# A change to a kernel

A Trainium2 kernel in Tile. Each change is traced through the code before it is run; then its result is given, and at the end why.

## The inputs

From the reference program:

~~~python
D_MODEL = 1024
BATCH = 1
SEQ = 1024
DEPTH = 1
SSM_GROUP = 16
SSM_WIDTH = D_MODEL // 2
SSM_GROUPS = SSM_WIDTH // SSM_GROUP
SSM_STATE = 64
CONV_WIDTH = D_MODEL
CONV_K = 3
D_FF = 4 * D_MODEL
NORM_EPS = 1e-6
DT_MIN = 1e-3
DT_MAX = 1e-1
SPLIT_SIZES = (SSM_WIDTH, CONV_WIDTH, CONV_WIDTH, CONV_WIDTH, D_MODEL, D_MODEL)
IN_COLS = sum(SPLIT_SIZES)
SPLIT_POINTS = tuple(int(v) for v in np.cumsum(SPLIT_SIZES)[:-1])
kernel_name = "hybrid_s5_shortconv_gated_block"
~~~

The reference program's inputs, by name, type and shape:

~~~text
x: float32 [1, 1024, 1024]
norm_mix_g: float32 [1, 1024]
w_in: float32 [1, 1024, 5632]
b_in: float32 [1, 5632]
lam_re: float32 [1, 32, 64]
lam_im: float32 [1, 32, 64]
log_dt: float32 [1, 32]
ssm_b_re: float32 [1, 32, 64, 16]
ssm_b_im: float32 [1, 32, 64, 16]
ssm_c_re: float32 [1, 32, 16, 64]
ssm_c_im: float32 [1, 32, 16, 64]
ssm_d: float32 [1, 512]
w_glu_a: float32 [1, 512, 1024]
w_glu_b: float32 [1, 512, 1024]
conv_w: float32 [1, 3, 1024]
conv_b: float32 [1, 1024]
w_conv_out: float32 [1, 1024, 1024]
w_out: float32 [1, 1024, 1024]
norm_mlp_g: float32 [1, 1024]
w_ff1: float32 [1, 1024, 4096]
w_ff2: float32 [1, 4096, 1024]
norm_final_g: float32 [1024]
~~~

## The kernel

This version passes the check below. Parts that the changes do not touch are left out, as marked.

~~~python
import math
from contextlib import ExitStack
import concourse.bass as bass
import concourse.tile as tile
from concourse import mybir
from concourse._compat import with_exitstack
from concourse.masks import make_identity
F32 = mybir.dt.float32
F32R = mybir.dt.float32r
I32 = mybir.dt.int32
AF = mybir.ActivationFunctionType
ALU = mybir.AluOpType
P = 128
D = 1024
S = 1024
HALF = 512
EPS = 1e-6
MAGIC = 12582912.0
NQ = 16
CH = 4
NC = S // CH
DFF = 4096
N_PLAIN = 4
N_GROUP = (32 - N_PLAIN) // 2
LAST = 256
PREPARE = 20.0
N_WARM = 9
BESIDE = {"u": 0.4, "val": 0.62, "cg": 0.25, "bg": 0.38, "co": 0.28, "gs": 0.5, "gc": 0.5, "glu": 0.3}
C_LRE, C_LIM, C_LDT, C_DSK, C_BIN, C_G1, C_G2, C_GF, C_CW, C_CB = 0, 16, 32, 48, 64, 108, 116, 124, 132, 156
N_PAR = 164
@with_exitstack
def block_kernel(ctx, tc, x_t, par, ssm, w_u, win, wco, wglu, wo, w1, w2, out):
    nc = tc.nc
    V, A, G, T = nc.vector, nc.scalar, nc.gpsimd, nc.tensor
    cpool = ctx.enter_context(tc.tile_pool(name="cpool", bufs=1))
    wpool = ctx.enter_context(tc.tile_pool(name="wpool", bufs=6))
    tpool = ctx.enter_context(tc.tile_pool(name="tpool", bufs=6))
    apool = ctx.enter_context(tc.tile_pool(name="apool", bufs=34))
    psum_ctx = ctx.enter_context(ExitStack())
    psum = psum_ctx.enter_context(tc.tile_pool(name="psum", bufs=8, space=bass.MemoryType.PSUM))
    def unit(name, dt=F32):
        return apool.tile([P, S], dt, tag="u", name=name)
    def half(name, dt=F32):
        return tpool.tile([P, HALF], dt, tag="t", name=name)
    def bank(name):
        return psum.tile([P, HALF], F32, tag="b", name=name)
    HS = [slice(0, HALF), slice(HALF, S)]
    pt = cpool.tile([P, N_PAR], F32, name="pt")
    ident = cpool.tile([P, P], F32, name="ident")
    ones32 = cpool.tile([P, P], F32, name="ones32")
    mhalf = cpool.tile([P, P], F32R, name="mhalf")
    def col(c):
        return pt[:, c:c + 1]
    stream = []
    raws, parts = {}, {}
    def w_load(n):
        if n < len(stream) and n not in raws:
            r = wpool.tile([P, 8, P], F32, tag="w", name=f"wr{n}")
            nc.sync.dma_start(r, stream[n])
            raws[n] = r
    def w_split(n):
        if n < len(stream):
            r = raws.pop(n)
            hi = wpool.tile([P, 8, P], F32R, tag="w", name=f"wh{n}")
            lo = wpool.tile([P, 8, P], F32R, tag="w", name=f"wl{n}")
            A.activation(hi, r, AF.Copy)
            V.tensor_sub(lo, r, hi.bitcast(F32))
            parts[n] = (hi, lo)
    beside = []
    clock = {"pe": 0.0, "credit": 0.0, "job": None}
    def start(gen):
        beside.append([gen, 0.0])
    def draw():
        moved = True
        while moved and clock["credit"] > 0:
            moved = False
            for item in list(beside):
                if item[1] > clock["pe"] or clock["credit"] <= 0:
                    continue
                moved = True
                took = next(item[0], None)
                if took is None:
                    beside.remove(item)
                elif took < 0:
                    item[1] = clock["pe"] - took
                else:
                    clock["credit"] -= took
        clock["credit"] = min(clock["credit"], 1.0)
    def drain():
        while beside:
            clock["pe"] += 1.0
            clock["credit"] = 1.0
            draw()
    def products(ps, w, idx, xs, cols, start=True, stop=True):
        wh, wl = w
        n = len(idx)
        for i, (j, (xh, xl)) in enumerate(zip(idx, xs)):
            T.matmul(ps, wh[:, j, :], xh[:, cols], start=start and i == 0, stop=False)
            T.matmul(ps, wh[:, j, :], xl[:, cols], start=False, stop=False)
            T.matmul(ps, wl[:, j, :], xh[:, cols], start=False, stop=stop and i == n - 1)
            t = 3 * 0.216 * (cols.stop - cols.start) / HALF
            clock["pe"] += t
            clock["credit"] += BESIDE.get(clock["job"], 0.0) * t
            if i % 4 == 3 or i == n - 1:
                draw()
# ... lines 106 to 154 left out
    spool = cvs.enter_context(tc.tile_pool(name="spool", bufs=1))
    swork = cvs.enter_context(tc.tile_pool(name="swork", bufs=12))
    xg = []
    sq = unit("sq")
    def add_square(k):
        if k == 0:
            A.activation(sq, xr[k], AF.Square)
        else:
            A.activation(xr[k], xr[k], AF.Square)
            V.tensor_add(sq, sq, xr[k])
    for k in range(8):
        xh, xl = unit(f"xh{k}", F32R), unit(f"xl{k}", F32R)
# ... lines 167 to 179 left out
    U = [None] * 4
    ut = [None] * 4
    def evac_u(b, ps):
        ut[b] = unit(f"ut{b}")
        for h in range(2):
            V.tensor_mul(ut[b][:, HS[h]], ps[h], rstd[:, HS[h]])
# ... lines 186 to 201 left out
    def sp(name, w=NQ):
        if name not in names:
            if name in ("th", "tl", "mags"):
                names[name] = spool.tile([P, w], F32, name=f"sp_{name}")
            else:
                o = scratch["used"]
                scratch["used"] = o + w
                names[name] = scratch["t"][:, o:o + w]
        return names[name]
    bc_raw = spool.tile([P, 4, NQ, 16], F32, name="bc_raw")
    bbr = spool.tile([P, NQ, 16], F32, name="bbr")
    bbi = spool.tile([P, NQ, 16], F32, name="bbi")
    asc_r = spool.tile([P, NQ, 5], F32, name="asc_r")
    asc_i = spool.tile([P, NQ, 5], F32, name="asc_i")
    dsc_r = spool.tile([P, NQ, 4], F32, name="dsc_r")
    dsc_i = spool.tile([P, NQ, 4], F32, name="dsc_i")
    iota = spool.tile([P, NC], F32, name="iota")
    Bk = spool.tile([P, 2, 2, P], F32, name="Bk")
    Vk2 = [spool.tile([P, 2, 2, 160], F32, name=f"Vk{i}") for i in range(2)]
    Mk2 = [spool.tile([P, 2, P], F32, name=f"Mk{i}") for i in range(2)]
    WT = spool.tile([P, 2, 2, P], F32, name="WT")
    def rint(dst, src):
        V.tensor_scalar(dst, src, MAGIC, MAGIC, op0=ALU.add, op1=ALU.subtract)
    class E:
        tensor_scalar = G.tensor_scalar
        tensor_copy = G.tensor_copy
        def scalar_tensor_tensor(out, a, scalar, b, op0, op1):
            t = sp("product", 2 * NQ)[:, :out.shape[1]]
            G.tensor_scalar(t, a, scalar, None, op0=op0)
            G.tensor_tensor(out, t, b, op=op1)
        def tensor_mul(out, a, b):
            G.tensor_tensor(out, a, b, op=ALU.mult)
        def tensor_add(out, a, b):
            G.tensor_tensor(out, a, b, op=ALU.add)
        def tensor_sub(out, a, b):
            G.tensor_tensor(out, a, b, op=ALU.subtract)
        def rint(out, a):
            G.tensor_scalar(out, a, MAGIC, MAGIC, op0=ALU.add, op1=ALU.subtract)
    def exp_into(dst, src, w, nm):
        x, k, r, p, k1 = (sp(f"e{nm}{i}", w) for i in range(5))
        i1, i2 = (sp(f"e{nm}{i}", w).bitcast(I32) for i in (5, 6))
# ... lines 243 to 260 left out
        ii = unit("iota_i").bitcast(I32)[:, :NC]
        G.iota(ii, pattern=[[1, NC]], base=0, channel_multiplier=0)
# ... lines 263 to 266 left out
        den, t3 = sp("den"), sp("t3")
# ... lines 268 to 280 left out
        t1, t2 = sp("t1"), sp("t2")
# ... lines 282 to 314 left out
        E.tensor_scalar(t1, k, 0.25, None, op0=ALU.mult)
        E.rint(t1, t1)
        E.scalar_tensor_tensor(m, t1, -4.0, k, op0=ALU.mult, op1=ALU.add)
        E.tensor_scalar(t1, m, 0.0, 2.0, op0=ALU.max, op1=ALU.mult)
# ... lines 319 to 374 left out
        E.tensor_scalar(t2, rh, c2l, None, op0=ALU.mult)
        E.scalar_tensor_tensor(t2, rl, 2.0 / math.pi, t2, op0=ALU.mult, op1=ALU.add)
        E.tensor_scalar(t1, rh, c2h, None, op0=ALU.mult)
# ... lines 378 to 383 left out
    def sh(name):
        return swork.tile([P, HALF], F32, tag="sh", name=name)
    def u_of(qq):
        return U[qq // 4][:, qq % 4, :]
# ... lines 388 to 423 left out
        V.tensor_scalar(f, a1, 0.25, None, op0=ALU.add)
# ... lines 425 to 429 left out
        A.activation(sn, a1, AF.Sin, scale=two_pi)
        A.activation(cs, f, AF.Sin, scale=two_pi)
# ... lines 432 to 469 left out
        yr, t2 = sh(f"yr{s}"), sh(f"t2{s}")
# ... lines 471 to 479 left out
        py = bank(f"psy{s}")
# ... lines 481 to 506 left out
    ssm_params()
    def inv_rms(ps, sums, nm):
        w = sums[0].shape[-1]
        n = w // P
# ... lines 511 to 522 left out
        V.scalar_tensor_tensor(y, z, 3.0, y, op0=ALU.subtract, op1=ALU.mult)
# ... lines 524 to 533 left out
        hi = t[:, 32:32 + n].bitcast(F32R)
# ... lines 535 to 537 left out
        for i, src in enumerate((hi.bitcast(F32), z)):
# ... lines 539 to 545 left out
        yield
        for i, d in enumerate(ds):
            T.matmul(ps, mhalf, d, start=i == 0, stop=i == 1)
        yield
    ps0 = [[bank(f"ps0_{e}_{h}") for h in range(2)] for e in range(3)]
    psr = [bank(f"psr{h}") for h in range(2)]
    rstd = unit("rstd")
    for i in range(N_WARM):
        T.matmul(psr[i % 2], mhalf, warm, start=True, stop=True)
    for k in range(8):
        xh, xl = xg[k]
        (wr, wh, wl), o = w0[k]
        if k == 6:
            steps = [inv_rms(psr[h], [sq[:, HS[h]]], f"r{h}") for h in range(2)]
            for g in steps:
                next(g)
        if k == 7:
            for h in range(2):
                next(steps[h])
                A.activation(rstd[:, HS[h]], psr[h], AF.Copy)
        for h in range(2):
            for e in range(3):
                wc = slice(o + e * P, o + (e + 1) * P)
                c = HS[h]
                T.matmul(ps0[e][h], wh[:, wc], xh[:, c], start=k == 0, stop=False)
                T.matmul(ps0[e][h], wh[:, wc], xl[:, c], start=False, stop=False)
                T.matmul(ps0[e][h], wl[:, wc], xh[:, c], start=False, stop=k == 7)
    w_split(0)
    w_load(2)
# ... lines 575 to 577 left out
    def ssm_z():
        for b in range(4):
            zt = late.tile([P, S], F32, tag="l", name=f"zt{b}")
            zv = zt.rearrange("p (c j) -> p j c", j=CH)
            for q in range(4):
                for j in range(CH):
                    o, i = zv[32 * q:32 * q + 32, j, :], U[b][32 * j:32 * j + 32, q, :]
                    if (q + j) % 2:
                        A.activation(o, i, AF.Copy, scale=0.5)
                    else:
                        V.tensor_scalar(o, i, 0.5, None, op0=ALU.mult)
                yield 0.4
            zh = late.tile([P, S], F32R, tag="l", name=f"zh{b}")
            zl = late.tile([P, S], F32R, tag="l", name=f"zl{b}")
            yield -2.0
            A.activation(zh, zt, AF.Copy)
            yield -2.0
            V.tensor_sub(zl, zt, zh.bitcast(F32))
# ... lines 596 to 598 left out
    Y = [None] * 8
    gs = [None] * 8
    merged = [None] * 8
    cur = {}
    late = None
    h = [None] * 8
    wo_w = []
    dram = ctx.enter_context(tc.tile_pool(name="dram", bufs=1, space=bass.MemoryType.DRAM))
    hd = [dram.tile([P, S], F32, tag=f"hd{i}", name=f"hd{i}") for i in range(8)]
    h2d = [dram.tile([P, S], F32, tag=f"h2d{i}", name=f"h2d{i}") for i in range(DFF // P)]
    def load_x(i):
        h[i] = late.tile([P, S], F32, tag="l", name=f"h{i}")
        nc.sync.dma_start(h[i], x_t[i * P:(i + 1) * P, :])
    def wtile(nm):
        return wpool.tile([P, 8, P], F32R, tag="w", name=nm)
    def raw_load(src, nm):
        r = wpool.tile([P, 8, P], F32, tag="w", name=f"r{nm}")
        nc.sync.dma_start(r, src)
        return r
    def cut(r, nm, mk):
        hi, lo = mk(f"h{nm}"), mk(f"l{nm}")
        A.activation(hi, r, AF.Copy)
        V.tensor_sub(lo, r, hi.bitcast(F32))
        return hi, lo
    wo_raw = {}
    def wo_load(i):
        if i < 8:
            r = unit(f"rwo{i}").rearrange("p (k m) -> p k m", k=8)
            nc.sync.dma_start(r, wo[i])
            wo_raw[i] = r
    def wo_cut(i):
        if i < 8:
            mk = lambda nm: unit(nm, F32R).rearrange("p (k m) -> p k m", k=8)
            wo_w.append(cut(wo_raw.pop(i), f"wo{i}", mk))
    def in_proj(n):
        ps = [bank(f"ps{n}_{i}") for i in range(2)]
        for i in range(2):
            products(ps[i], parts[n], range(8), xg, HS[i])
        return ps
    for n in range(n_main):
        job = order[n]
        k, i = job[0], job[1]
        clock["job"] = k
# ... lines 642 to 644 left out
        w = parts.get(n)
        if k == "glu" and i >= 2:
            wo_load(i - 2)
            if i > 2:
# ... lines 649 to 652 left out
        if k == "gs" and i == 1:
            drain()
            cvs.close()
            late = ctx.enter_context(tc.tile_pool(name="late", bufs=12))
            start(ssm_z())
        if k == "glu" and i == 0:
            drain()
        if k in base:
            ps = in_proj(n)
        elif k == "co":
            ps = []
            for ii in range(4):
                for hh in range(2):
                    p = bank(f"pc{n}_{ii}_{hh}")
                    products(p, w, [2 * ii, 2 * ii + 1], vg[2 * i:2 * i + 2], HS[hh])
                    o = 4 * job[2] + ii
                    if i == 0:
                        if hh == 0:
                            Y[o] = unit(f"Y{o}")
                        A.activation(Y[o][:, HS[hh]], p, AF.Copy)
                    else:
                        V.tensor_add(Y[o][:, HS[hh]], p, Y[o][:, HS[hh]])
        elif k == "glu":
            ps = []
            for hh in range(2):
                for ab in (1, 0):
                    p = bank(f"pg{n}_{ab}_{hh}")
                    products(p, w, range(4 * ab, 4 * ab + 4), zz, HS[hh])
                    ps.append(p)
        if k == "u":
            evac_u(i, ps)
            start(cut_u())
            start(ssm_step(0))
        elif k == "val":
            cur["v"] = []
            for hh in range(2):
                t, t2 = half(f"v1_{n}_{hh}"), half(f"v2_{n}_{hh}")
                V.tensor_mul(t, ps[hh], rstd[:, HS[hh]])
                A.activation(t2, t, AF.Identity, bias=col(C_BIN + base[k] + i))
                cur["v"].append(t2)
        elif k == "cg":
            vp = spool.tile([P, S + 2], F32, tag="vp", name=f"vp{i}")
# ... lines 695 to 727 left out
        elif k in ("gs", "gc"):
# ... lines 729 to 756 left out
    r2 = unit("r2")
    def wo_half(hh, after):
        c = HS[hh]
        for i in range(8):
            if hh == 0:
                wo_load(i + 6)
                wo_cut(i + 5)
            p = bank(f"pw{hh}_{i}")
            products(p, wo_w[i], range(8), merged, c)
            V.tensor_add(h[i][:, c], p, h[i][:, c])
            nc.gpsimd.dma_start(hd[i][:, c], h[i][:, c])
            if i == 0:
                A.activation(ssum[:, c], h[i][:, c], AF.Square)
            else:
                t = half(f"sq{hh}_{i}")
                A.activation(t, h[i][:, c], AF.Square)
                V.tensor_add(ssum[:, c], ssum[:, c], t)
            after(i)
    def rms_steps(hh):
        c = HS[hh]
        p = bank(f"pr2{hh}")
        g = inv_rms(p, [ssum[:, c]], f"n{hh}")
        next(g)
        yield
        next(g)
        A.activation(r2[:, c], p, AF.Copy)
        yield
    xop = {}
    def put(name, kb, src):
        if (name, kb // 2) not in xop:
            xop[name, kb // 2] = [unit(f"x{q}{name}{kb // 2}", F32R) for q in "hl"]
        o = slice((kb % 2) * HALF, (kb % 2 + 1) * HALF)
        hi, lo = (t[:, o] for t in xop[name, kb // 2])
        A.activation(hi, src, AF.Copy)
        low.append((lo, src, hi))
        lows(2)
    low = []
    def lows(keep=0):
        while len(low) > keep:
            lo, src, hi = low.pop(0)
            V.tensor_sub(lo, src, hi.bitcast(F32))
    def operand(name, kb):
        o = slice((kb % 2) * HALF, (kb % 2 + 1) * HALF)
        return [t[:, o] for t in xop[name, kb // 2]]
    def normed(k, hh):
        c = HS[hh]
        V.scalar_tensor_tensor(h[k][:, c], h[k][:, c], col(C_G2 + k), r2[:, c], op0=ALU.mult, op1=ALU.mult)
        put(f"B{1 + k // 4}{1 + hh}", k % 4, h[k][:, c])
    rms = {}
    def during_second(i):
        if i == 0:
            rms[0] = rms_steps(0)
            next(rms[0])
        elif i == 1:
            next(rms[0])
        elif i < 6:
            for k in ((0, 1), (4, 5), (2, 3), (6, 7))[i - 2]:
                normed(k, 0)
            if i == 5:
                lows()
        if i >= 4:
            plain_cut(i - 4)
    plain_w = []
    def plain_cut(i):
        if i < N_PLAIN and len(plain_w) == i:
            mk = wtile if i < 2 else lambda nm: unit(nm, F32R).rearrange("p (k m) -> p k m", k=8)
            plain_w.append(cut(raw_load(w1[i], f"p{i}"), f"p{i}", mk))
    def square_out(b, hh, r):
        f = half(f"f{b}_{hh}")
        V.tensor_mul(f, r, r)
        nc.gpsimd.dma_start(h2d[b][:, HS[hh]], f)
    def plain(b, hh, beside=None, mid=None):
        p = bank(f"pp{b}_{hh}")
        wh, wl = plain_w[b]
        for i, k in enumerate((0, 1, 4, 5, 2, 3, 6, 7)):
            xh, xl = operand(f"B{1 + k // 4}{1 + hh}", k % 4)
            T.matmul(p, wh[:, k, :], xh, start=i == 0, stop=False)
            T.matmul(p, wh[:, k, :], xl, start=False, stop=False)
            T.matmul(p, wl[:, k, :], xh, start=False, stop=i == 7)
            if i == 3 and mid:
                mid()
        if beside:
            beside()
        r = half(f"r{b}_{hh}")
        A.activation(r, p, AF.Relu)
        square_out(b, hh, r)
    wo_half(0, lambda i: None)
    wo_half(1, during_second)
    def ltile(nm, dt):
        return late.tile([P, S], dt, tag="l", name=nm).rearrange("p (a k m) -> p a k m", a=2, k=4)
    def utile(nm, dt):
        return unit(nm, dt).rearrange("p (a k m) -> p a k m", a=2, k=4)
    gw = {}
    def group_load(g):
        if g < N_GROUP:
            rs = []
            for j in range(2):
                r = wpool.tile([P, 8, P], F32, tag="w", name=f"g{g}_{j}")
                nc.sync.dma_start(r, w1[N_PLAIN + 2 * g + j])
                rs.append(r.rearrange("p (a k) m -> p a k m", a=2))
            gw[g] = {"raw": rs}
    def group_steps(g):
        if g >= N_GROUP:
            return
        (r0, r1), w = gw[g]["raw"], gw[g]
        def hi_of(nm, mk, src, n=2):
            hi = mk(f"gh{nm}{g}", F32R)
            A.activation(hi[:, :n], src, AF.Copy)
            return hi
        def lo_of(nm, mk, src, hi, n=2):
            lo = mk(f"gl{nm}{g}", F32R)
            V.tensor_sub(lo[:, :n], src, hi[:, :n].bitcast(F32))
            return lo
        t1 = utile(f"gs1_{g}", F32)
        V.tensor_add(t1[:, 0], r1[:, 0], r1[:, 1])
        V.tensor_add(t1[:, 1], t1[:, 0], r0[:, 0])
        h0 = hi_of("0", ltile, r0)
        yield
        h1 = hi_of("1", utile, t1)
        l0 = lo_of("0", ltile, r0, h0)
        w["P1"], w["P2"] = ((h0[:, i], l0[:, i]) for i in range(2))
        yield
        t2 = ltile(f"gs2_{g}", F32)
        V.tensor_add(t2[:, 0], t1[:, 1], r0[:, 1])
        V.tensor_add(t2[:, 1], r0[:, 0], r1[:, 0])
        l1 = lo_of("1", utile, t1, h1)
        w["P5"], w["P6"] = ((h1[:, i], l1[:, i]) for i in range(2))
        yield
        h2_ = hi_of("2", ltile, t2)
        yield
        l2 = lo_of("2", ltile, t2, h2_)
        w["P3"], w["P7"] = ((h2_[:, i], l2[:, i]) for i in range(2))
        h3 = hi_of("3", ltile, r1[:, 1:], 1)
        yield
        l3 = lo_of("3", ltile, r1[:, 1:], h3, 1)
        w["P4"] = (h3[:, 0], l3[:, 0])
    X_OF = {"P1": "B11", "P2": "B21", "P3": "B22", "P4": "t4", "P5": "t1", "P6": "n2", "P7": "t3"}
    def chain(p, g, name, first):
        wh, wl = gw[g][name]
        for kb in range(4):
            xh, xl = operand(X_OF[name], kb)
            T.matmul(p, wh[:, kb, :], xh, start=first and kb == 0, stop=False, skip_group_check=True)
            T.matmul(p, wh[:, kb, :], xl, start=False, stop=False, skip_group_check=True)
            T.matmul(p, wl[:, kb, :], xh, start=False, stop=kb == 3, skip_group_check=True)
    def sum_steps():
        for kb in range(4):
            t = half(f"t1_{kb}")
            V.tensor_sub(t, h[kb][:, HS[0]], h[kb][:, HS[1]])
            put("t1", kb, t)
            yield
        for kb in range(4):
            b11, b12 = (h[kb][:, HS[i]] for i in range(2))
            V.tensor_sub(b12, b12, h[kb + 4][:, HS[1]])
            V.tensor_sub(b11, b11, b12)
            put("n2", kb, b11)
            yield
        for kb in range(4):
            put("t3", kb, h[kb][:, HS[1]])
            b21 = h[kb + 4][:, HS[0]]
            V.tensor_sub(b21, b21, h[kb][:, HS[0]])
            put("t4", kb, b21)
            yield
        lows()
        yield
    sums = sum_steps()
    def some(n, *ks):
        def f():
            for k in ks:
                normed(k, 1)
            if ks and n:
                lows()
            for _ in range(n):
                next(sums, None)
        return f
    def rms_first():
        rms[1] = rms_steps(1)
        next(rms[1])
    def group_first():
        for _ in range(3):
            next(prep)
    group_load(0)
    prep = group_steps(0)
    plain(0, 0, group_first, rms_first)
    plain(1, 0, some(0, 0, 1, 4, 5), lambda: next(rms[1]))
    plain(2, 0, some(0, 2, 3, 6, 7))
    lows()
    plain(3, 0, some(3))
    plain(2, 1, some(3))
    plain(3, 1, some(2))
    group_load(1)
    plain(0, 1, some(2))
    seeds = [bank(f"seed{i}") for i in range(2)]
    for s in seeds:
        T.matmul(s, mhalf, operand("B11", 0)[0], start=True, stop=True)
    plain(1, 1, some(1))
    for _ in sums:
        pass
    prep0 = prep
    def finish_c21(g):
        r = half(f"r21_{g}")
        A.activation(r, seeds[g % 2], AF.Relu)
        square_out(N_PLAIN + 2 * g + 1, 0, r)
    def relu_square_out(b, hh, t):
        V.scalar_tensor_tensor(t, t, 0.0, t, op0=ALU.max, op1=ALU.mult)
        nc.gpsimd.dma_start(h2d[b][:, HS[hh]], t)
    n_slab = DFF // (4 * P)
    slab = {}
    raw2 = {}
    w2p = {}
    def slab_load(s):
        for c in range(4):
            t = unit(f"hr{s}_{c}")
            nc.sync.dma_start(t, h2d[4 * s + c])
            raw2[s, c] = t
    def slab_cut(s, c):
        t = raw2.pop((s, c))
        hi, lo = unit(f"fh{s}_{c}", F32R), unit(f"fl{s}_{c}", F32R)
        A.activation(hi, t, AF.Copy)
        V.tensor_sub(lo, t, hi.bitcast(F32))
        slab.setdefault(s, []).append((hi, lo))
    def w2_cut(n, mk):
        w2p[n] = cut(raw_load(w2[n], f"w2_{n}"), f"w2_{n}", mk)
    for g in range(N_GROUP):
        last_g = g == N_GROUP - 1
        b0 = N_PLAIN + 2 * g
        group_load(g + 2)
        if g == 0:
            for _ in prep0:
                pass
        prep = group_steps(g + 1)
        seed = seeds[g % 2]
        pa, pe = bank(f"pa{g}"), bank(f"pe{g}")
        chain(pa, g, "P1", True)
        A.activation(seed, pa, AF.Copy, scale=-1.0)
        next(prep, None)
        if g:
            chain(seeds[(g - 1) % 2], g - 1, "P4", False)
            finish_c21(g - 1)
        chain(pe, g, "P5", True)
        sv = late.tile([P, S], F32, tag="l", name=f"sv{g}")
        s5, v2 = (sv[:, c] for c in HS)
        A.activation(s5, pe, AF.Copy)
        next(prep, None)
        if last_g:
            slab_load(0)
        chain(pa, g, "P2", False)
        r = half(f"r11_{g}")
        A.activation(r, pa, AF.Relu)
        square_out(b0, 0, r)
        next(prep, None)
        if last_g:
            slab_cut(0, 0)
            slab_cut(0, 1)
        chain(seed, g, "P6", False)
        A.activation(v2, seed, AF.Copy)
        next(prep, None)
        if last_g:
            slab_cut(0, 2)
        chain(pe, g, "P3", False)
        t = half(f"c12_{g}")
        V.tensor_sub(t, pe, v2)
        relu_square_out(b0, 1, t)
        next(prep, None)
        if last_g:
            slab_cut(0, 3)
            w2_cut(0, wtile)
        chain(seed, g, "P7", False)
        t = half(f"c22_{g}")
        V.tensor_sub(t, seed, s5)
        relu_square_out(b0 + 1, 1, t)
        for _ in prep:
            pass
    chain(seeds[(N_GROUP - 1) % 2], N_GROUP - 1, "P4", False)
    finish_c21(N_GROUP - 1)
    h = []
    for e in range(8):
        t = late.tile([P, S], F32, tag="l", name=f"ha{e}")
        nc.sync.dma_start(t, hd[e])
        h.append(t)
    for s in range(n_slab - 1):
        slab_load(s + 1)
        for g in range(4):
            n = 4 * s + g
            if n + 1 < 4 * (n_slab - 1):
                w2_cut(n + 1, wtile)
            if s == n_slab - 2:
                mk = lambda nm: unit(nm, F32R).rearrange("p (k m) -> p k m", k=8)
                w2_cut(4 * (n_slab - 1) + g, mk)
            slab_cut(s + 1, g)
            for ii in range(2):
                e = 2 * g + ii
                for hh in range(2):
                    p = bank(f"pf{n}_{ii}_{hh}")
                    products(p, w2p[n], range(4 * ii, 4 * ii + 4), slab[s], HS[hh])
                    V.tensor_add(h[e][:, HS[hh]], p, h[e][:, HS[hh]])
    fw = [w2p[4 * (n_slab - 1) + g] for g in range(4)]
    xs = slab[n_slab - 1]
    def finish(c0, sums, hf):
        p = bank(f"pz{c0}")[:, :LAST]
        g = inv_rms(p, sums, f"z{c0}")
        yield
        next(g)
        yield
        yield
        next(g)
        for i in range(4):
            t = hf[i // 2][:, 2 * (i % 2):2 * (i % 2) + 2, :]
            V.tensor_mul(t, t, p.unsqueeze(1).to_broadcast([P, 2, LAST]))
            o = out[i * 2 * P:(i + 1) * 2 * P, c0:c0 + LAST]
            nc.sync.dma_start(o.rearrange("(e p) t -> p e t", p=P), t)
            if i % 2:
                yield
    pend = None
    for c0 in range(0, S, LAST):
        c = slice(c0, c0 + LAST)
        sums = unit(f"sums{c0}")[:, :LAST]
        hf = [unit(f"hf{c0}_{i}").rearrange("p (e t) -> p e t", e=4) for i in range(2)]
        squares = []
        for e in range(8):
            p = bank(f"pl{c0}_{e}")[:, :LAST]
            products(p, fw[e // 2], range(4 * (e % 2), 4 * (e % 2) + 4), xs, c)
            t = hf[e // 4][:, e % 4, :]
            V.tensor_add(t, p, h[e][:, c])
            sq_e = half(f"zs{c0}_{e}")[:, :LAST] if e else sums
            A.activation(sq_e, t, AF.Square)
            squares.append(sq_e)
            if e < 6:
                A.activation(t, t, AF.Copy, scale=col(C_GF + e))
            if e > 1:
                V.tensor_add(sums, sums, squares[e - 1])
            if pend:
                next(pend, None)
        for e in (6, 7):
            t = hf[1][:, e - 4, :]
            A.activation(t, t, AF.Copy, scale=col(C_GF + e))
        pend = finish(c0, [sums, squares[7]], hf)
    for _ in pend:
        pass
def _layout(x, norm_mix_g, w_in, b_in, lam_re, lam_im, log_dt, ssm_b_re, ssm_b_im, ssm_c_re, ssm_c_im,
            ssm_d, w_glu_a, w_glu_b, conv_w, conv_b, w_conv_out, w_out, norm_mlp_g, w_ff1, w_ff2,
# ... lines 1097 to 1100 left out
    def state(a):
        return a.reshape(NQ, 2, 64).transpose(1, 2, 0).reshape(P, NQ)
    def chan(a):
        return a.reshape(-1, P).T
    dt = np.broadcast_to(log_dt[0].reshape(NQ, 2).T[:, None, :], (2, 64, NQ)).reshape(P, NQ)
    dsk = np.broadcast_to(ssm_d[0].reshape(NQ, 32).T[None], (CH, 32, NQ)).reshape(P, NQ)
    par = np.concatenate(
        [state(lam_re[0]), state(lam_im[0]), dt, dsk, chan(b_in[0]), chan(norm_mix_g[0]), chan(norm_mlp_g[0]),
         chan(norm_final_g)] + [chan(conv_w[0, t]) for t in range(3)] + [chan(conv_b[0])], axis=1)
    b4 = [a[0].reshape(NQ, 2, 64, 16).transpose(1, 2, 0, 3).reshape(P, 256) for a in (ssm_b_re, ssm_b_im)]
    c4 = [a[0].reshape(NQ, 2, 16, 64).transpose(1, 3, 0, 2).reshape(P, 256) for a in (ssm_c_re, ssm_c_im)]
    def blocks(w):
        return c(w.reshape(w.shape[0] // P, P, w.shape[1] // P, P).transpose(2, 1, 0, 3))
    win = blocks(w_in[0])
    co = w_conv_out[0].reshape(4, 2, P, 2, 4, P).transpose(0, 3, 2, 4, 1, 5).reshape(8, P, 8, P)
    gl = np.stack([w_glu_a[0], w_glu_b[0]]).reshape(2, 4, P, 8, P).transpose(3, 2, 0, 1, 4).reshape(8, P, 8, P)
# ... lines 1117 to 1122 left out
def kernel(**inputs):
# ... lines 1124 to 1128 left out
    aps = {
        k: nc.dram_tensor(f"in_{k}", a.shape, mybir.dt.from_np(a.dtype), kind="ExternalInput").ap()
        for k, a in arrays.items()
    }
    out = nc.dram_tensor("out_t", (D, S), F32, kind="ExternalOutput").ap()
# ... lines 1134 to 1138 left out
~~~

## The check

Each version is built for the chip and then run in the instruction-level simulator with its race detector on. The run must end, and the outputs must be finite and agree with the reference within bounds. A version can fail by a data race, a semaphore race, a deadlock, NaN or inf, wrong values, a read of memory that it has not written, or a refusal by the build. The simulator fills memory that was never written with NaN and refuses most reads of bytes that still belong to an earlier tile. Tile gives a tile its slot at its first write; tiles of one tag take their slots in the order in which the code first writes them, while other ready work may be reordered; a deadlock over slots is found when the kernel is built. The race detector takes semaphore waits and drains, with what follows from them, as order. Queue order serves between TensorE's matmuls and transposes, except in the row-tile case below; on another engine it does not order a compute instruction's write after an earlier compute instruction's read, whatever the distance. It also counts as data races, when nothing orders them, two engines on one PSUM bank and 32-partition quadrant, reads included; two matmuls from different row tiles of one tiling mode into one bank and quadrant; and two Pool instructions in which different Q7 cores both read or both write the same 16 partitions, the cores being counted from each operand's start partition. A wait on an engine's compute instruction covers its earlier compute instructions. Most reads of SBUF or PSUM bytes last written under another tensor's name are refused, padding included.

## Change 1, to the kernel above

~~~diff
--- before.py
+++ after.py
@@ -22,12 +22,15 @@
 DFF = 4096
 N_PLAIN = 4
 N_GROUP = (32 - N_PLAIN) // 2
+FIRST_PLAIN = 32 - N_PLAIN
+N_CHUNK = 3
 LAST = 256
 PREPARE = 20.0
 N_WARM = 9
 BESIDE = {"u": 0.4, "val": 0.62, "cg": 0.25, "bg": 0.38, "co": 0.28, "gs": 0.5, "gc": 0.5, "glu": 0.3}
 C_LRE, C_LIM, C_LDT, C_DSK, C_BIN, C_G1, C_G2, C_GF, C_CW, C_CB = 0, 16, 32, 48, 64, 108, 116, 124, 132, 156
 N_PAR = 164
+X_OF = {"P1": "B11", "P5": "t1", "P2": "B21", "P6": "n2", "P3": "B22", "P7": "t3", "P4": "t4"}
 @with_exitstack
 def block_kernel(ctx, tc, x_t, par, ssm, w_u, win, wco, wglu, wo, w1, w2, out):
     nc = tc.nc
@@ -605,12 +608,18 @@
     wo_w = []
     dram = ctx.enter_context(tc.tile_pool(name="dram", bufs=1, space=bass.MemoryType.DRAM))
     hd = [dram.tile([P, S], F32, tag=f"hd{i}", name=f"hd{i}") for i in range(8)]
-    h2d = [dram.tile([P, S], F32, tag=f"h2d{i}", name=f"h2d{i}") for i in range(DFF // P)]
+    h2d = {i: dram.tile([P, S], F32, tag=f"h2d{i}", name=f"h2d{i}") for i in range(8 * N_CHUNK, DFF // P)}
+    xd = {
+        (q, nm): dram.tile([P, 4, HALF], F32, tag=f"xd{q}{nm}", name=f"xd{q}{nm}")
+        for q in range(N_CHUNK) for nm in X_OF.values()
+    }
     def load_x(i):
         h[i] = late.tile([P, S], F32, tag="l", name=f"h{i}")
         nc.sync.dma_start(h[i], x_t[i * P:(i + 1) * P, :])
     def wtile(nm):
         return wpool.tile([P, 8, P], F32R, tag="w", name=nm)
+    def blocks8(nm):
+        return unit(nm, F32R).rearrange("p (k m) -> p k m", k=8)
     def raw_load(src, nm):
         r = wpool.tile([P, 8, P], F32, tag="w", name=f"r{nm}")
         nc.sync.dma_start(r, src)
@@ -628,8 +637,7 @@
             wo_raw[i] = r
     def wo_cut(i):
         if i < 8:
-            mk = lambda nm: unit(nm, F32R).rearrange("p (k m) -> p k m", k=8)
-            wo_w.append(cut(wo_raw.pop(i), f"wo{i}", mk))
+            wo_w.append(cut(wo_raw.pop(i), f"wo{i}", blocks8))
     def in_proj(n):
         ps = [bank(f"ps{n}_{i}") for i in range(2)]
         for i in range(2):
@@ -819,8 +827,8 @@
     plain_w = []
     def plain_cut(i):
         if i < N_PLAIN and len(plain_w) == i:
-            mk = wtile if i < 2 else lambda nm: unit(nm, F32R).rearrange("p (k m) -> p k m", k=8)
-            plain_w.append(cut(raw_load(w1[i], f"p{i}"), f"p{i}", mk))
+            mk = wtile if i < 2 else blocks8
+            plain_w.append(cut(raw_load(w1[FIRST_PLAIN + i], f"p{i}"), f"p{i}", mk))
     def square_out(b, hh, r):
         f = half(f"f{b}_{hh}")
         V.tensor_mul(f, r, r)
@@ -839,62 +847,82 @@
             beside()
         r = half(f"r{b}_{hh}")
         A.activation(r, p, AF.Relu)
-        square_out(b, hh, r)
+        square_out(FIRST_PLAIN + b, hh, r)
     wo_half(0, lambda i: None)
     wo_half(1, during_second)
-    def ltile(nm, dt):
-        return late.tile([P, S], dt, tag="l", name=nm).rearrange("p (a k m) -> p a k m", a=2, k=4)
-    def utile(nm, dt):
-        return unit(nm, dt).rearrange("p (a k m) -> p a k m", a=2, k=4)
+    def four(t):
+        return t.rearrange("p (a k m) -> p a k m", a=2, k=4)
+    def l4(nm):
+        return four(late.tile([P, S], F32R, tag="l", name=nm))
+    def u4(nm):
+        return four(unit(nm, F32R))
     gw = {}
+    def rows_of(g):
+        if g < 2:
+            return 8 * N_CHUNK + 2 * g, 8 * N_CHUNK + 2 * g + 1
+        q, c = divmod(g - 2, 4)
+        return 8 * q + c, 8 * q + 4 + c
     def group_load(g):
+        if g >= N_GROUP + 4 * N_CHUNK:
+            return
         if g < N_GROUP:
-            rs = []
-            for j in range(2):
-                r = wpool.tile([P, 8, P], F32, tag="w", name=f"g{g}_{j}")
-                nc.sync.dma_start(r, w1[N_PLAIN + 2 * g + j])
-                rs.append(r.rearrange("p (a k) m -> p a k m", a=2))
-            gw[g] = {"raw": rs}
-    def group_steps(g):
-        if g >= N_GROUP:
-            return
+            srcs = [w1[b] for b in rows_of(g)]
+        else:
+            q, e = divmod(g - N_GROUP, 4)
+            srcs = [w2[4 * (2 * q + a) + e] for a in range(2)]
+        gw[g] = {"raw": [
+            raw_load(src, f"g{g}_{j}").rearrange("p (a k) m -> p a k m", a=2) for j, src in enumerate(srcs)
+        ]}
+    def w_parts(g):
         (r0, r1), w = gw[g]["raw"], gw[g]
-        def hi_of(nm, mk, src, n=2):
-            hi = mk(f"gh{nm}{g}", F32R)
-            A.activation(hi[:, :n], src, AF.Copy)
-            return hi
-        def lo_of(nm, mk, src, hi, n=2):
-            lo = mk(f"gl{nm}{g}", F32R)
-            V.tensor_sub(lo[:, :n], src, hi[:, :n].bitcast(F32))
-            return lo
-        t1 = utile(f"gs1_{g}", F32)
-        V.tensor_add(t1[:, 0], r1[:, 0], r1[:, 1])
-        V.tensor_add(t1[:, 1], t1[:, 0], r0[:, 0])
-        h0 = hi_of("0", ltile, r0)
-        yield
-        h1 = hi_of("1", utile, t1)
-        l0 = lo_of("0", ltile, r0, h0)
-        w["P1"], w["P2"] = ((h0[:, i], l0[:, i]) for i in range(2))
-        yield
-        t2 = ltile(f"gs2_{g}", F32)
-        V.tensor_add(t2[:, 0], t1[:, 1], r0[:, 1])
-        V.tensor_add(t2[:, 1], r0[:, 0], r1[:, 0])
-        l1 = lo_of("1", utile, t1, h1)
-        w["P5"], w["P6"] = ((h1[:, i], l1[:, i]) for i in range(2))
-        yield
-        h2_ = hi_of("2", ltile, t2)
-        yield
-        l2 = lo_of("2", ltile, t2, h2_)
-        w["P3"], w["P7"] = ((h2_[:, i], l2[:, i]) for i in range(2))
-        h3 = hi_of("3", ltile, r1[:, 1:], 1)
-        yield
-        l3 = lo_of("3", ltile, r1[:, 1:], h3, 1)
-        w["P4"] = (h3[:, 0], l3[:, 0])
-    X_OF = {"P1": "B11", "P2": "B21", "P3": "B22", "P4": "t4", "P5": "t1", "P6": "n2", "P7": "t3"}
+        second = g >= N_GROUP
+        a11, a22 = r0[:, 0], r1[:, 1]
+        a12, a21 = (r1[:, 0], r0[:, 1]) if second else (r0[:, 1], r1[:, 0])
+        full, single = (r1, a11) if second else (r0, a22)
+        src = {"0": full, "3": single}
+        of = {"1": ("P5", "P6"), "2": ("P3", "P7"), "0": ("P2", "P4") if second else ("P1", "P2"),
+              "3": ("P1",) if second else ("P4",)}
+        hi, lo = {}, {}
+        def tile_for(kind, nm):
+            if nm == "3":
+                return half(f"g{kind}3_{g}", F32R).rearrange("p (k m) -> p k m", k=4)
+            return (u4 if second and nm != "1" else l4)(f"g{kind}{nm}_{g}")
+        def sums(nm):
+            t = four(unit(f"gs{nm}_{g}")) if g == 0 else wpool.tile(
+                [P, 8, P], F32, tag="w", name=f"gs{nm}_{g}").rearrange("p (a k) m -> p a k m", a=2)
+            src[nm] = t
+            if nm == "1":
+                V.tensor_add(t[:, 0], a21, a22)
+                V.tensor_add(t[:, 1], t[:, 0], a11)
+            else:
+                V.tensor_add(t[:, 0], src["1"][:, 1], a12)
+                V.tensor_add(t[:, 1], a11, a21)
+        def high(nm):
+            hi[nm] = tile_for("h", nm)
+            A.activation(hi[nm], src[nm], AF.Copy)
+        def lower(nm):
+            lo[nm] = tile_for("l", nm)
+            V.tensor_sub(lo[nm], src[nm], hi[nm].bitcast(F32))
+            for i, name in enumerate(of[nm]):
+                w[name] = (hi[nm], lo[nm]) if nm == "3" else (hi[nm][:, i], lo[nm][:, i])
+        return sums, high, lower
+    def steps_of(g, plan):
+        for step in plan:
+            for what in step.split():
+                gw[g]["do"]["shl".index(what[0])](what[1])
+            yield
+    FIRST = ["s1 h0", "s2 h1 l0", "h2 l1", "l2"], ["", "", "h3", "l3"]
+    SECOND = ["", "", "", "s1 h3", "h1 l3", "l1"], ["s2 h0", "l0 h2", "l2"]
+    def group_steps(g, own):
+        if g >= N_GROUP + 4 * N_CHUNK:
+            return iter(())
+        if "do" not in gw[g]:
+            gw[g]["do"] = w_parts(g)
+        return steps_of(g, (SECOND if g >= N_GROUP else FIRST)[own])
     def chain(p, g, name, first):
         wh, wl = gw[g][name]
         for kb in range(4):
-            xh, xl = operand(X_OF[name], kb)
+            xh, xl = operand(X_OF[name], kb) if g < N_GROUP else operand2(g, X_OF[name], kb)
             T.matmul(p, wh[:, kb, :], xh, start=first and kb == 0, stop=False, skip_group_check=True)
             T.matmul(p, wh[:, kb, :], xl, start=False, stop=False, skip_group_check=True)
             T.matmul(p, wl[:, kb, :], xh, start=False, stop=kb == 3, skip_group_check=True)
@@ -932,10 +960,10 @@
         rms[1] = rms_steps(1)
         next(rms[1])
     def group_first():
-        for _ in range(3):
-            next(prep)
+        next(prep0)
+        next(prep0)
     group_load(0)
-    prep = group_steps(0)
+    prep0 = group_steps(0, 0)
     plain(0, 0, group_first, rms_first)
     plain(1, 0, some(0, 0, 1, 4, 5), lambda: next(rms[1]))
     plain(2, 0, some(0, 2, 3, 6, 7))
@@ -951,104 +979,212 @@
     plain(1, 1, some(1))
     for _ in sums:
         pass
-    prep0 = prep
-    def finish_c21(g):
-        r = half(f"r21_{g}")
-        A.activation(r, seeds[g % 2], AF.Relu)
-        square_out(N_PLAIN + 2 * g + 1, 0, r)
-    def relu_square_out(b, hh, t):
+    def relu_square(t):
         V.scalar_tensor_tensor(t, t, 0.0, t, op0=ALU.max, op1=ALU.mult)
-        nc.gpsimd.dma_start(h2d[b][:, HS[hh]], t)
     n_slab = DFF // (4 * P)
     slab = {}
     raw2 = {}
     w2p = {}
     def slab_load(s):
         for c in range(4):
-            t = unit(f"hr{s}_{c}")
-            nc.sync.dma_start(t, h2d[4 * s + c])
+            t = unit(f"fl{s}_{c}", F32R)
+            nc.sync.dma_start(t.bitcast(F32), h2d[4 * s + c])
             raw2[s, c] = t
     def slab_cut(s, c):
-        t = raw2.pop((s, c))
-        hi, lo = unit(f"fh{s}_{c}", F32R), unit(f"fl{s}_{c}", F32R)
-        A.activation(hi, t, AF.Copy)
-        V.tensor_sub(lo, t, hi.bitcast(F32))
+        hi, lo = unit(f"fh{s}_{c}", F32R), raw2.pop((s, c))
+        A.activation(hi, lo.bitcast(F32), AF.Copy)
+        V.tensor_sub(lo, lo.bitcast(F32), hi.bitcast(F32))
         slab.setdefault(s, []).append((hi, lo))
-    def w2_cut(n, mk):
+    def w2_cut(n, mk=wtile):
         w2p[n] = cut(raw_load(w2[n], f"w2_{n}"), f"w2_{n}", mk)
-    for g in range(N_GROUP):
-        last_g = g == N_GROUP - 1
-        b0 = N_PLAIN + 2 * g
-        group_load(g + 2)
-        if g == 0:
-            for _ in prep0:
-                pass
-        prep = group_steps(g + 1)
+    xq = {}
+    def x_load(q, name):
+        ts = []
+        for u in range(2):
+            t = unit(f"xl{q}{name}{u}", F32R)
+            nc.sync.dma_start(t.bitcast(F32), xd[q, name][:, 2 * u:2 * u + 2, :].rearrange("p k t -> p (k t)"))
+            ts.append(t)
+        xq[q, name] = ts
+    def x_cut(q, name):
+        ops = []
+        for u, t in enumerate(xq[q, name]):
+            hi = unit(f"xh{q}{name}{u}", F32R)
+            A.activation(hi, t.bitcast(F32), AF.Copy)
+            low.append((t, t.bitcast(F32), hi))
+            lows(1)
+            ops.append((hi, t))
+        lows()
+        xq[q, name] = ops
+    def operand2(g, name, kb):
+        return [t[:, (kb % 2) * HALF:(kb % 2 + 1) * HALF] for t in xq[(g - N_GROUP) // 4, name][kb // 2]]
+    def seven(g, after):
         seed = seeds[g % 2]
         pa, pe = bank(f"pa{g}"), bank(f"pe{g}")
         chain(pa, g, "P1", True)
         A.activation(seed, pa, AF.Copy, scale=-1.0)
-        next(prep, None)
-        if g:
-            chain(seeds[(g - 1) % 2], g - 1, "P4", False)
-            finish_c21(g - 1)
+        after(0)
+        if g not in (0, N_GROUP):
+            last_product(g - 1)
+        after(1)
         chain(pe, g, "P5", True)
-        sv = late.tile([P, S], F32, tag="l", name=f"sv{g}")
-        s5, v2 = (sv[:, c] for c in HS)
+        s5, v2 = half(f"s5_{g}"), half(f"v2_{g}")
         A.activation(s5, pe, AF.Copy)
-        next(prep, None)
-        if last_g:
-            slab_load(0)
+        after(2)
         chain(pa, g, "P2", False)
-        r = half(f"r11_{g}")
-        A.activation(r, pa, AF.Relu)
-        square_out(b0, 0, r)
-        next(prep, None)
-        if last_g:
-            slab_cut(0, 0)
-            slab_cut(0, 1)
+        done(g, "c11", pa, None)
+        after(3)
         chain(seed, g, "P6", False)
         A.activation(v2, seed, AF.Copy)
-        next(prep, None)
-        if last_g:
-            slab_cut(0, 2)
+        after(4)
         chain(pe, g, "P3", False)
-        t = half(f"c12_{g}")
-        V.tensor_sub(t, pe, v2)
-        relu_square_out(b0, 1, t)
-        next(prep, None)
-        if last_g:
-            slab_cut(0, 3)
-            w2_cut(0, wtile)
+        done(g, "c12", pe, v2)
+        after(5)
         chain(seed, g, "P7", False)
-        t = half(f"c22_{g}")
-        V.tensor_sub(t, seed, s5)
-        relu_square_out(b0 + 1, 1, t)
-        for _ in prep:
-            pass
-    chain(seeds[(N_GROUP - 1) % 2], N_GROUP - 1, "P4", False)
-    finish_c21(N_GROUP - 1)
+        done(g, "c22", seed, s5)
+        after(6)
+    def last_product(g):
+        chain(seeds[g % 2], g, "P4", False)
+        done(g, "c21", seeds[g % 2], None)
+    held = {}
+    def done(g, quad, ps, less):
+        i, hh = int(quad[1]) - 1, int(quad[2]) - 1
+        if g >= N_GROUP:
+            y = h[2 * ((g - N_GROUP) % 4) + i][:, HS[hh]]
+            V.tensor_add(y, ps, y)
+            if less is not None:
+                V.tensor_sub(y, y, less)
+            return
+        paired = g >= 2
+        q, c = divmod(g - 2, 4)
+        def out_of(name, t):
+            nc.gpsimd.dma_start(xd[q, name][:, c, :], t)
+        hold = held.setdefault(g, {})
+        if paired and quad == "c11":
+            hold.update({k: unit(f"hold{k}_{g}") for k in "a"})
+        elif paired and quad == "c12":
+            hold.update({k: unit(f"hold{k}_{g}") for k in "b"})
+        elif paired and quad == "c22":
+            hold.update({k: unit(f"hold{k}_{g}") for k in "c"})
+        if paired and quad != "c21":
+            t = hold[{"c11": "a", "c12": "a", "c22": "c"}[quad]][:, HS[1 if quad == "c12" else 0]]
+        else:
+            t = half(f"{quad}_{g}")
+        if less is None:
+            r = half(f"r{quad}_{g}")
+            A.activation(r, ps, AF.Relu)
+            V.tensor_mul(t, r, r)
+        else:
+            V.tensor_sub(t, ps, less)
+            relu_square(t)
+        if not paired:
+            nc.gpsimd.dma_start(h2d[rows_of(g)[i]][:, HS[hh]], t)
+            return
+        if quad != "c12":
+            out_of(f"B{quad[1:]}", t)
+        if quad == "c12":
+            t1 = hold["b"][:, HS[0]]
+            V.tensor_sub(t1, hold["a"][:, HS[0]], t)
+            out_of("t1", t1)
+        elif quad == "c22":
+            t3, n2 = hold["b"][:, HS[1]], hold["c"][:, HS[1]]
+            V.tensor_sub(t3, hold["a"][:, HS[1]], t)
+            out_of("t3", t3)
+            V.tensor_sub(n2, hold["a"][:, HS[0]], t3)
+            out_of("n2", n2)
+        elif quad == "c21":
+            t4 = half(f"t4_{g}")
+            V.tensor_sub(t4, t, hold["c"][:, HS[1]])
+            out_of("t4", t4)
+    plain_slab = 2 * N_CHUNK
+    for g in range(N_GROUP):
+        last_g = g == N_GROUP - 1
+        if g == 0:
+            for _ in prep0:
+                pass
+        preps = [group_steps(g, 1), group_steps(g + 1, 0) if not last_g else iter(())]
+        def after(i):
+            for prep in preps:
+                next(prep, None)
+            if i == 4 and g + 2 < N_GROUP:
+                group_load(g + 2)
+            if last_g:
+                if i == 2:
+                    slab_load(plain_slab)
+                elif 3 <= i:
+                    slab_cut(plain_slab, i - 3)
+                if i == 4:
+                    w2_cut(4 * plain_slab)
+        seven(g, after)
+    last_product(N_GROUP - 1)
     h = []
     for e in range(8):
         t = late.tile([P, S], F32, tag="l", name=f"ha{e}")
         nc.sync.dma_start(t, hd[e])
         h.append(t)
-    for s in range(n_slab - 1):
-        slab_load(s + 1)
-        for g in range(4):
-            n = 4 * s + g
-            if n + 1 < 4 * (n_slab - 1):
-                w2_cut(n + 1, wtile)
-            if s == n_slab - 2:
-                mk = lambda nm: unit(nm, F32R).rearrange("p (k m) -> p k m", k=8)
-                w2_cut(4 * (n_slab - 1) + g, mk)
-            slab_cut(s + 1, g)
-            for ii in range(2):
-                e = 2 * g + ii
-                for hh in range(2):
-                    p = bank(f"pf{n}_{ii}_{hh}")
-                    products(p, w2p[n], range(4 * ii, 4 * ii + 4), slab[s], HS[hh])
-                    V.tensor_add(h[e][:, HS[hh]], p, h[e][:, HS[hh]])
+    names_x = list(X_OF.values())
+    g0 = N_GROUP
+    for j in range(16):
+        n, ii, hh = 4 * plain_slab + j // 4, (j // 2) % 2, j % 2
+        if j % 4 == 0 and j < 12:
+            w2_cut(n + 1)
+        if j == 9:
+            group_load(g0)
+            prep = group_steps(g0, 0)
+        e = 2 * (j // 4) + ii
+        p = bank(f"pf{n}_{ii}_{hh}")
+        products(p, w2p[n], range(4 * ii, 4 * ii + 4), slab[plain_slab], HS[hh])
+        V.tensor_add(h[e][:, HS[hh]], p, h[e][:, HS[hh]])
+        if j % 2 and j < 12:
+            x_load(0, names_x[j // 2])
+            if j > 1:
+                x_cut(0, names_x[j // 2 - 1])
+        if j >= 10:
+            next(prep, None)
+    group_load(g0 + 1)
+    for g in range(g0, g0 + 4 * N_CHUNK):
+        q, e = divmod(g - g0, 4)
+        final = g == g0 + 4 * N_CHUNK - 1
+        preps = [group_steps(g, 1), group_steps(g + 1, 0)]
+        def after(i):
+            if e == 0:
+                if q == 0:
+                    if i == 0:
+                        x_cut(0, "t3")
+                        x_load(0, "t4")
+                    elif i == 2:
+                        x_cut(0, "t4")
+                elif i == 0:
+                    x_cut(q, "B22")
+                elif i == 1:
+                    x_load(q, "t4")
+                elif i == 2:
+                    x_cut(q, "t3")
+                elif i == 4:
+                    x_cut(q, "t4")
+            if e == 3 and not final:
+                if i != 1:
+                    x_load(q + 1, names_x[max(i - 1, 0)])
+                if i >= 3:
+                    x_cut(q + 1, names_x[i - 3])
+            if final:
+                if i == 0:
+                    slab_load(n_slab - 1)
+                if i in (2, 4):
+                    for k in range(3) if i == 2 else (3,):
+                        n = 4 * (n_slab - 1) + k
+                        w2p[n] = raw_load(w2[n], f"w2_{n}")
+                if i >= 2:
+                    if i < 6:
+                        slab_cut(n_slab - 1, i - 2)
+                    if i > 2:
+                        n = 4 * (n_slab - 1) + i - 3
+                        w2p[n] = cut(w2p[n], f"w2_{n}", blocks8)
+            for prep in preps:
+                next(prep, None)
+            if i == 6:
+                group_load(g + 2)
+        seven(g, after)
+    last_product(g0 + 4 * N_CHUNK - 1)
     fw = [w2p[4 * (n_slab - 1) + g] for g in range(4)]
     xs = slab[n_slab - 1]
     def finish(c0, sums, hf):
~~~

### Trace

1. Hunks in order.
   - Constants: `FIRST_PLAIN = 28`, `N_CHUNK = 3`, `X_OF` moved to module level.
   - DRAM: `h2d` becomes a dict for 24..31; 21 new tiles `xd[q, name]` of [128, 4, 512].
   - `blocks8` replaces lambdas on tag "u".
   - Plain blocks move to w1 rows 28..31.
   - `rows_of`, `group_load`, `w_parts`, `steps_of`, `group_steps`: tags "w" (raws, sums), "l", "u", "t" (high and low parts); `chain` reads `operand2` for g >= 14.
   - `slab_load` and `slab_cut` work in place; `x_load` and `x_cut` are new on tag "u".
   - `seven`, `last_product`, `done`: two seed banks, pa and pe, `hold` tiles, halves.
   - Loops: 14 first groups, 16 steps of slab 6, 12 second groups, then slab 7.

2. Algebra of the seven products, as `_layout` shows no hunk and its w1 lines are left out. Does the scheme need host signs that the new pairing would break? With S = A21+A22: P1 = A11·B11, P5 = S(B11−B12), P6 = (S+A11)(B11−B12+B22), P3 = (S+A11+A12)B22, P7 = (A11+A21)(B12−B22), P4 = A22(B21−B11+B12−B22). c12 = P5+P3−(P6−P1) = A11·B12+A12·B22. c22 = P6−P1+P7−P5 = A21·B12+A22·B22. c21 = P6−P1+P7+P4 = A21·B11+A22·B21. All hold with plain signs, so any pairing of output rows works.

3. Row mapping. g=0: 24, 25; g=1: 26, 27; g=2: q=0, c=0, rows 0, 4; g=7: q=1, c=1, rows 9, 13; g=13: q=2, c=3, rows 19, 23. Plain writes 28..31. All 32 rows occur once. `h2d` is indexed only for 24..31, which exist.

4. Second weights. The slab loop shows `w2[4*s+g]` index `4*ii+k` is K block k of slab s, output 2g+ii. `r0[:, 0]` is output 0, slab 2q; `r1[:, 0]` is output 0, slab 2q+1, and it is taken as a12; `r0[:, 1]` is a21. `full` = r1 gives (a12, a22) for ("P2", "P4"), `single` = a11 for P1. The targets `h[2 * ((g - N_GROUP) % 4) + i]` match.

5. Operands through DRAM. c11 is in a[:512], c12 in a[512:]. t1 = c11−c12; t3 = c12−c22; n2 = c11−t3 = B11−B12+B22; t4 = c21−n2. These equal step 2. B12 is never stored and `X_OF` never asks for it. Each `xd` tile gets columns c=0..3 from groups 2+4q..5+4q. The q=2 t4 column comes from `last_product(N_GROUP - 1)`, well before `x_load(2, "t4")`. A pair of k blocks flattened to [128, 1024] agrees with `kb // 2`, `kb % 2`.

6. Are weight parts ready before use? First kind: group g+1 gets s1 h0, s2 h1 l0, h2 l1, l2 at after(0..3) of g; its h3, l3 come at after(2), after(3) of its own seven, and P4 runs one seven later. Second kind: s1 h3, h1 l3, l1 at after(3..5) of the previous; s2 h0, l0 h2, l2 at after(0..2) of its own. P1 and P5 use the former, P2 runs after after(2), P3 and P7 later. For g=14, j=10..15 makes exactly six `next(prep, None)` calls. Every `w[name]` exists when read.

7. Tag "w", 6 slots. At `group_load(1)`: four plain tiles, r1 of group 0, two new: seven. Does this deadlock? The second load waits for `plain(0, 1, ...)`, whose matmuls need no new "w" tile; group 0's sums use `unit`, so it resolves. Middle of the first phase: r1 of g, two raws of g+1, s1, s2 = 5. At j=9: parts of 26 and 27 (4) plus two raws = 6. Start of g=14: raws 14, s1, raws 15 = 5, then s2 makes 6, and s1 dies there. Later groups repeat this: load at after(6), s2 at after(0). Final group at i=2: s2 and three raws = 4. Fits.

8. Tag "l", 12 slots. In the plains: eight h plus h0, h1, l0 = 11; h2, l1, l2 follow the drained `sums`. In seven(g): six of g plus five of g+1 by after(2) = 11; l2 is written after P2 has freed two. The removed `sv` was another user. Second phase: eight `ha`, then two of g and two of g+1 = 12 at most. ssum's pool is left out, but its last reads precede the group loop, and the plain phase has three extra tiles as before. No cycle appears.

9. Tag "t", 6 slots. Peak is h3, l3, s5, v2, and r or t, with a second half for unpaired c11: r and t with h3, s5 = 4. At `last_product`: h3, l3 release after the chain, then r, t, t4. In the second phase h3, l3 of g+1 with s5, v2 = 4. Every release is by earlier code.

10. Tag "u", 34 slots. Plains: s1 and s2 of group 0 live together (2), where the old gs1, h1, l1 left two; with 32 operand tiles that is 34. Group phase: 28 operands, hold a, b, c = 31, c being released at the next `last_product` before c11. At g=13 after(2): B11 and t1 are gone, so 20+4. j=11: slab 6 has 8, five cut names 20, t3 2 = 30. In g=14: 28 plus h0, l0, h2, l2 = 32, slab 6 being dead.

11. Turn of q at e=3. i=0 loads B11 after P1 freed it: 26 + 3 weights = 29. i=3: 16 old + 4+2+2 = 24, plus 4. i=5: 8 + 12+2+2 = 24, plus 4. i=6 loads `names_x[5]` = t3. Next seven, i=0: `x_cut(q, "B22")` gives 26 with old t4, plus 3 = 29; t4 loads at i=1, after `last_product` used the old one through `(g - N_GROUP) // 4`. Cuts: B22 before P3, t3 at i=2 before P7, t4 at i=4 before P4. Final: 24 + 4 for `slab_load(7)` + 3 = 31. All under 34.

12. PSUM: two seeds plus pa, pe; slab-6 banks rotate in the other six. Is a seed still valid after that phase? Nothing else holds its bank, so the bits set by the seed's `start=True` matmul stay set; engine writes do not change bits (the Trainium skill, PSUM — Partial Sum Buffer), so P6, P7, P4 add onto −P1. The seed for g is rewritten after g−2's P4. Matmuls, ScalarE and VectorE meet only on tracked tiles.

13. In-place cuts: DMA fills `t.bitcast(F32)`, ScalarE reads it to hi, then VectorE writes t as F32R at identical elements. The last writer before the matmul is the rounding subtract, same tensor name. `low` is empty before x_cut. Each VectorE op has at most one PSUM input, and SBUF operands start at partition 0. DMAs neither cast (both sides F32) nor touch PSUM.

14. Closures: `after` reads e, q, final, preps of the current trip; `prep` and `n` are local to it. `done` sees the rebound `h`. `group_steps(26, 0)` returns `iter(())`. Slab 7: loads at i=2 (28, 29, 30) and 4 (31), cuts at i=3..6, slab cuts i=2..5; fw and xs are full.

15. Weighing: algebra, indices, readiness and slot counts close. The riskiest new access is `x_load` reading `xd` and being cut in place while slots are nearly full; `operand2` with the cuts of step 11 closes it. What remains is the added rounding of a second seven-product scheme and a builder rule on F32R tiles first filled by DMA. Forecast: it passes.

Verdict before the run: it passes the check (chance of passing: 82 in 100).

### Result

The version passed the check. It also gave the right result on a Trainium2 chip.

## Why change 1 passed

A near version deadlocked:

~~~text
DeadlockException: Deadlock detected!
Tile rw2_31_10327 (needed by I-10328, InstDMACopy from kernel.py::625) is waiting for a slot of tag 'w' of pool 'wpool' (bufs=6); all of that tag's slots are held by gs1_25_10246, rg25_0_10175, rg25_1_10177, rw2_28_10321, rw2_29_10323, rw2_30_10325.
If the tiles on a line above must be live at the same time, raise bufs= for their tag or give some of them another tag.
  line 1269, in kernel: with tile.TileContext(nc) as tc, tc.manual_schedule():
~~~

From that version to this one:

~~~diff
--- before.py
+++ after.py
@@ -1170,8 +1170,9 @@
                 if i == 0:
                     slab_load(n_slab - 1)
-                    for k in range(4):
+                if i in (2, 4):
+                    for k in range(3) if i == 2 else (3,):
                         n = 4 * (n_slab - 1) + k
                         w2p[n] = raw_load(w2[n], f"w2_{n}")
-                elif i >= 2:
+                if i >= 2:
                     if i < 6:
                         slab_cut(n_slab - 1, i - 2)
~~~

The deciding place is tag `w` of `wpool` (6 slots) in the final second-kind group, g=25. When `after(0)` begins, three slots are held: `rg25_0`, `rg25_1` and `gs1_25`. In `after`, the `if final:` block stands before `for prep in preps`, so step "s2 h0" follows it. That step is the last read of `gs1_25` and of `rg25_0`; `l0` one step later is the last read of `rg25_1`.

The near version issued four raw loads at i=0: 3 + 4 = 7. Its message names exactly the three tiles above plus `rw2_28`, `rw2_29`, `rw2_30` as holders, with `rw2_31` waiting. Every holder's release comes later in the code: the first three by the steps just named, the raws by `cut` at i=3 and after. Tag order also puts `gs2_25`, which "s2" must write, behind `rw2_31`. That closes the cycle.

The passing line is `if i in (2, 4):`. At i=0 the s2 tile makes 4. By i=2 only `gs2_25` is live, so `range(3)` makes 4. At i=3 `l2` of i=2 has freed it and one raw is cut. At i=4 the raws 29, 30 and 31 make 3. The rule, first writes in code order and a cycle found while building, is the stated allocator behaviour; the message confirms it.

The trace in hindsight. Step 7 decided it. It recounts correctly: 7 wanted at `group_load(1)`, resolved by `plain(0, 1, ...)`; 5 in the middle; 6 at j=9; 6 once s2 of g=14 is written; 4 in the final group at i=2. Step 10 overcounts the plain phase: the four `B12` tiles are last read by the matmuls of `plain(1, 1, ...)`, before `some(1)` first writes the second pair of `t3` and `t4`, so at most 28 operand tiles are live and the tag reaches 30 there, not 34. The error is on the safe side. Step 15 named `x_load` and the in-place cut as riskiest, while the near version broke on `w` in g=25, a place step 7 had counted without noting that `if final:` precedes the prep steps. The pass settles, for the check, the doubts about added rounding and about F32R tiles first filled through `bitcast(F32)`; the chip run gave the right result too. Step 8 rested on left-out lines for the pool of `ssum`.

To carry over. When raw loads are moved ahead in a hand-scheduled loop, count the tag's live tiles at the exact statement, and check that every slot needed is released by code before that load, or by later work that does not itself wait behind it (as `plain(0, 1, ...)` in step 7), including sum tiles whose last reader runs later in the same callback.
